# A change to a kernel

A Trainium2 kernel in Tile. Each change is traced through the code before it is run; then its result is given, and at the end why.

## The inputs

From the reference program:

~~~python
D_MODEL = 1024
BATCH = 1
SEQ = 256
DEPTH = 2
CTX_LEN = 256
GRID_W = 64
N_BRANCH = 3
BRANCH_W = D_MODEL // 2
HEAD_DIM = 64
ML_HEADS = 4
ML_HEAD_DIM = BRANCH_W // ML_HEADS
ML_CHUNK = 64
GQA_HEADS = BRANCH_W // HEAD_DIM
GQA_KV_HEADS = 2
GQA_GROUP = GQA_HEADS // GQA_KV_HEADS
NA_HEADS = BRANCH_W // HEAD_DIM
NA_WIN_R = 8
NA_WIN_C = 16
Q_BLOCK = 128
ROPE_THETA = 10000.0
FFN_DIM = ((8 * D_MODEL // 3 + 127) // 128) * 128
CONV_K = 3
EPS = 1e-6
IN_SIZES = (BRANCH_W, BRANCH_W, BRANCH_W, BRANCH_W, 4 * ML_HEADS,
            GQA_HEADS * HEAD_DIM, GQA_KV_HEADS * HEAD_DIM, GQA_KV_HEADS * HEAD_DIM,
            NA_HEADS * HEAD_DIM, NA_HEADS * HEAD_DIM, NA_HEADS * HEAD_DIM,
            N_BRANCH * D_MODEL)
IN_SPLITS = tuple(sum(IN_SIZES[:i + 1]) for i in range(len(IN_SIZES) - 1))
D_IN = sum(IN_SIZES)
kernel_name = 'hybrid_mlstm_gqa_natten_dit_block'
~~~

The reference program's inputs, by name, type and shape:

~~~text
x: float32 [1, 256, 1024]
c: float32 [1, 1024]
ctx: float32 [1, 256, 1024]
c_ctx: float32 [1024]
w_mod: float32 [2, 1024, 6144]
b_mod: float32 [2, 6144]
g_pre_mix: float32 [2, 1024]
g_post_mix: float32 [2, 1024]
g_pre_ffn: float32 [2, 1024]
g_post_ffn: float32 [2, 1024]
w_in: float32 [2, 1024, 7440]
b_ml_gates: float32 [2, 16]
g_ml_out: float32 [2, 512]
g_q: float32 [2, 64]
g_k: float32 [2, 64]
na_rpb: float32 [2, 8, 15, 31]
w_branch: float32 [2, 3, 512, 1024]
w_out: float32 [2, 1024, 1024]
w_up: float32 [2, 1024, 5632]
conv_w: float32 [2, 3, 5632]
conv_b: float32 [2, 5632]
w_down: float32 [2, 2816, 1024]
~~~

## The kernel

This version passes the check below. Parts that the changes do not touch are left out, as marked.

~~~python
from collections import deque
import numpy as np
import concourse.bass as bass
import concourse.tile as tile
from concourse import mybir
F32 = mybir.dt.float32
F32R = mybir.dt.float32r
BF16 = mybir.dt.bfloat16
I32 = mybir.dt.int32
ACTF = mybir.ActivationFunctionType
ALU = mybir.AluOpType
AX = mybir.AxisListType
D = 1024
DEPTH = 2
SEQ = 256
CTX = 256
GRID_W = 64
FFN = 2816
NFT = FFN // 128
EPS = 1e-6
BIG = 1e30
C_MQ, C_MK, C_MV, C_MO, C_A, C_NQ, C_NK, C_NV, C_ZG = 0, 512, 1024, 1536, 2048, 2832, 3344, 3856, 4368
ML, GA, NA = 0, 1, 2
CTXS, LATS = 0, 1
KEYS = ("sh1", "sc1", "ga1", "sh2", "sc2", "ga2")
class Raw:
    def __init__(self, src, kk, n, early=False):
        self.early = early
        self.src, self.kk, self.n, self.tile, self.left = src, kk, n, None, 0
class Piece:
    def __init__(self, raw, emit, k0=0, kn=0, split=True, pre=None, side=1, need=None, share=None):
        self.raw, self.emit, self.k0, self.kn, self.split = raw, emit, k0, kn, split
        self.pre, self.side, self.need = pre, side, need
        self.hi = self.lo = None
        self.hold = False
        self.share = share
        if raw:
            raw.left += 1
class Builder:
    def __init__(self, tc, A, out):
        self.tc, self.nc, self.A, self.out = tc, tc.nc, A, out
        self.prog = []
        self.side = deque()
        self.st = {}
        self.pend = []
        self.later = []
    def pools(self, ctx):
        tc = self.tc
        mk = lambda name, bufs, **kw: ctx.enter_context(tc.tile_pool(name=name, bufs=bufs, **kw))
        self.p_const = mk("const", 1)
        self.p_raw = mk("raw", 6)
        self.p_w = mk("w", 4)
        self.p_u = mk("u", 1)
        self.free = [f"u{i}" for i in range(8)]
        self.held = {}
        self.p_t = mk("t", 15)
        self.p_s = mk("s", 24)
        self.p_sb = mk("sb", 7)
        self.p_l = mk("lay", 1)
        self.p_ps = mk("ps", 4, space=bass.MemoryType.PSUM)
        self.p_pt = mk("pt", 4, space=bass.MemoryType.PSUM)
    def u(self, shape, dt=F32, name="u"):
        n = 1
        for d in shape[1:]:
            n *= d
        assert n <= 2112
        if not self.free:
            raise RuntimeError(f"no slot for {name}: " + str([t[1].name for t in self.held.values()]))
        tag = self.free.pop(0)
        t = self.p_u.tile(shape, dt, tag=tag, name=name)
        self.held[id(t)] = (tag, t)
        return t
    def u_free(self, *tiles):
        for t in tiles:
            self.free.append(self.held.pop(id(t))[0])
    def t(self, shape=(128, 512), dt=F32, name="t"):
        return self.p_t.tile(list(shape), dt, tag="t", name=name)
    def sm(self, shape, dt=F32, name="sm"):
        n = 1
        for d in shape[1:]:
            n *= d
        return self.p_s.tile(list(shape), dt, tag="s", name=name) if n <= 16 else self.p_sb.tile(
            list(shape), dt, tag="sb", name=name)
    def bank(self, main=True, name="bank"):
        if main:
            return self.p_ps.tile([128, 512], F32, tag="m", name=name)
        return self.p_pt.tile([128, 512], F32, tag="s", name=name)
    def const(self, shape, dt=F32, name="c"):
        return self.p_const.tile(list(shape), dt, tag=name, name=name)
    def rsqrt(self, y, v, mul):
        nc = self.nc
        n = v.shape[1]
        a = self.sm([128, n], name="rs_a")
        if n > 2:
            b = self.sm([128, n], name="rs_b")
            nc.vector.tensor_scalar(a, v, mul, EPS, op0=ALU.mult, op1=ALU.add)
            nc.vector.tensor_scalar(y.bitcast(I32), a.bitcast(I32), 1, None, op0=ALU.logical_shift_right)
            nc.vector.tensor_scalar(y.bitcast(I32), y.bitcast(I32), -1, 0x5F3759DF, op0=ALU.mult, op1=ALU.add)
            for _ in range(3):
                nc.vector.tensor_tensor(b, y, y, op=ALU.mult)
                nc.vector.scalar_tensor_tensor(b, b, -0.5, a, op0=ALU.mult, op1=ALU.mult)
                nc.vector.scalar_tensor_tensor(y, b, 1.5, y, op0=ALU.add, op1=ALU.mult)
            return
        nc.gpsimd.tensor_scalar(a, v, mul, EPS, op0=ALU.mult, op1=ALU.add)
        nc.gpsimd.tensor_tensor(y, a, self.mhalf.to_broadcast(list(v.shape)), op=ALU.pow)
    def load_consts(self):
        nc, A = self.nc, self.A
        cv = self.const([128, 8, 2], name="cv")
        nc.sync.dma_start(out=cv, in_=A["cvec"])
        self.x0 = {LATS: self.u([128, 2, 1024], name="x"), CTXS: self.u([128, 2, 1024], name="x")}
        nc.sync.dma_start(out=self.x0[LATS], in_=A["x"].rearrange("(i p) d -> p i d", p=128))
        nc.sync.dma_start(out=self.x0[CTXS], in_=A["ctx"].rearrange("(i p) d -> p i d", p=128))
        self.SC = self.const([128, 8, 34], name="SC")
        nc.vector.memset(self.SC, 0.0)
        nc.scalar.activation(out=self.SC[:, :, 2:4], in_=cv, func=ACTF.Silu)
        self.I = self.const([128, 128], name="ident")
        self.bcol = self.const([128, DEPTH, 6, 8], name="bcol")
        self.gcol = self.const([128, DEPTH, 4, 8], name="gcol")
        for t, n in ((self.I, "ident"), (self.bcol, "bcol"), (self.gcol, "gcol")):
            nc.gpsimd.dma_start(out=t, in_=A[n])
        self.J = self.const([128, 128], name="rev")
        self.SH = self.const([128, 128], name="shf")
        self.E8 = self.const([128, 8], name="e8")
        self.POS = self.const([128, 2, 128], name="pos")
        self.HThi = self.const([128, 8, 512], F32R, name="HThi")
        self.HTlo = self.const([128, 8, 512], F32R, name="HTlo")
        self.mhalf = self.const([128, 1], name="mhalf")
        nc.gpsimd.memset(self.mhalf, -0.5)
        one = self.const([128, 1], name="one")
        nc.gpsimd.memset(one, 1.0)
        self.ONE = one.to_broadcast([128, 512])
        for l in range(DEPTH):
            self.st[l, "cw"] = self.const([128, 2 * NFT, 4], name=f"cw{l}")
    def load_consts2(self):
        nc, A = self.nc, self.A
        for t, n in ((self.J, "rev"), (self.SH, "shf"), (self.E8, "e8"), (self.POS, "pos")):
            nc.gpsimd.dma_start(out=t, in_=A[n])
        for l in range(DEPTH):
            nc.gpsimd.dma_start(out=self.st[l, "cw"], in_=A["conv"][l])
    def run(self):
        nc = self.nc
        prog = self.prog
        raws = []
        for p in prog:
            if p.raw and (not raws or raws[-1] is not p.raw):
                raws.append(p.raw)
        state = {"raw": 0, "live": 0, "split": 0}
        RB = 6
        def dma():
            while state["raw"] < len(raws):
                r = raws[state["raw"]]
                if r.early and self.free:
                    r.tile = self.u([128, r.kk, r.n], name="raw")
                elif state["live"] < RB:
                    r.early = False
                    r.tile = self.p_raw.tile([128, r.kk, r.n], F32, tag="raw", name="raw")
                    state["live"] += 1
                else:
                    break
                nc.sync.dma_start(out=r.tile, in_=r.src)
                state["raw"] += 1
        def use(p):
            p.raw.left -= 1
            if p.raw.left == 0:
                if p.raw.early:
                    self.u_free(p.raw.tile)
                else:
                    state["live"] -= 1
                dma()
        def split(p):
            if not p.split:
                return
            p.hi = self.p_w.tile([128, p.kn, p.raw.n], F32R, tag="hi", name="whi")
            p.lo = self.p_w.tile([128, p.kn, p.raw.n], F32R, tag="lo", name="wlo")
            src = p.raw.tile[:, p.k0:p.k0 + p.kn, :]
            nc.scalar.copy(p.hi, src)
            nc.vector.tensor_tensor(p.lo, src, p.hi.bitcast(F32), op=ALU.subtract)
            use(p)
        dma()
        ahead = 0
        for i, p in enumerate(prog):
            if i and prog[i].split and state["split"] > i:
                ahead -= 1
            if p.hold:
# ... lines 185 to 191 left out
                p.then()
            while state["split"] < len(prog) and state["split"] <= i + 6:
                q = prog[state["split"]]
                if q.hold and state["split"] > i:
# ... lines 196 to 211 left out
            else:
                p.emit(p.raw.tile)
                use(p)
            for f in later:
# ... lines 216 to 218 left out
    def flush(self):
        while self.later:
            self.later.pop(0)()
    def step(self):
        while self.side:
            try:
                next(self.side[0])
                return
            except StopIteration:
                self.side.popleft()
    def add_side(self, g, key=None):
        if key:
            self.st[key] = g
        self.side.append(g)
        return g
    def finish(self, *keys):
        for key in keys:
            g = self.st.pop(key, None)
            while g is not None and g in self.side:
                self.step()
    def drain(self):
        while self.side:
            for _ in self.side[0]:
                pass
            self.side.popleft()
    def mm3(self, out, wh, wl, xh, xl, first, last, w_stationary):
        nc = self.nc
        if w_stationary:
            prs = ((wh, xh), (wh, xl), (wl, xh))
        else:
            prs = ((xh, wh), (xh, wl), (xl, wh))
        for i, (l, r) in enumerate(prs):
            nc.tensor.matmul(out, l, r, start=first and i == 0, stop=last and i == 2)
    def block(self, src, nk, n, kind, groups, X, evac, koff=0, side=1, need=None, after=None, main=4, pair=True):
        banks = {}
        pieces = []
        for k0 in range(0, nk, 2):
            pieces.append((Raw(src[:, k0:k0 + 2, :], 2, n), k0, 0, 2))
        two = pair and kind == "wst" and groups[0][2] - groups[0][1] == 256 and len(groups) % 2 == 0
        per = 2 if two else 1
        for pi, (raw, kb, k0, kn) in enumerate(pieces):
            def emit(hi, lo, pi=pi, kb=kb, kn=kn, gis=range(len(groups))):
                xh, xl = X()
                for gi in gis:
                    g = groups[gi]
                    if pi == 0 and gi % per == 0:
                        banks[gi // per] = self.bank(gi // per < main)
                    b = banks[gi // per]
                    if two:
                        b = b[:, 256 * (gi % 2):256 * (gi % 2) + 256]
                    for k in range(kn):
                        first = pi == 0 and k == 0 and gi % per == 0
                        last = pi == len(pieces) - 1 and k == kn - 1 and gi % per == per - 1
                        kk = koff + kb + k
                        if kind == "nat":
                            self.mm3(b[:, :n], hi[:, k, :], lo[:, k, :], xh[:, kk, g * 128:(g + 1) * 128],
                                     xl[:, kk, g * 128:(g + 1) * 128], first, last, False)
                        else:
                            j, t0, t1 = g
                            self.mm3(b[:, :t1 - t0], hi[:, k, j * 128:(j + 1) * 128],
                                     lo[:, k, j * 128:(j + 1) * 128], xh[:, kk, t0:t1], xl[:, kk, t0:t1],
                                     first, last, True)
                    if pi == len(pieces) - 1 and gi % per == per - 1:
                        bb = banks[gi // per]
                        rest = [evac(groups[gi - per + 1 + x], bb[:, 256 * x:256 * x + 256] if two else bb)
                                for x in range(per)]
                        for f in rest:
                            if f:
                                f()
                if pi == len(pieces) - 1 and after and gis[-1] == len(groups) - 1:
                    after()
            self.prog.append(Piece(raw, emit, k0, kn, side=side, need=need if pi == 0 else None))
    def down_block(self, src, nk, x_of, tts, evac, pre_of=None, need=None, after=None, side=1, main=4, tail=0, mid=None,
                   hooks={}):
        banks = {}
        kept = []
        for k in range(nk):
            raw = Raw(src[:, k:k + 1, :], 1, 1024)
            def mm(ti, hf, k, hi, lo):
                if k == 0:
                    banks[ti, hf] = self.bank(2 * ti + hf < main)
                xh, xl = x_of(k, tts[ti])
                hs = slice(512 * hf, 512 * hf + 512)
                self.mm3(banks[ti, hf], hi[:, 0, hs], lo[:, 0, hs], xh, xl, k == 0, k == nk - 1, False)
                if k == nk - 1:
                    evac(ti, hf, banks[ti, hf])
            def emit(hi, lo, k=k):
                if k in hooks:
                    hooks[k]()
                late = k >= nk - tail
                if late:
                    kept.append((k, hi, lo))
                for ti in range(1 if late else len(tts)):
                    for hf in range(2):
                        mm(ti, hf, k, hi, lo)
                if k == nk - 1:
                    if late:
                        if mid:
                            mid()
                        for ti in range(1, len(tts)):
                            for hf in range(2):
                                for kk, h, w in kept:
                                    mm(ti, hf, kk, h, w)
                    if after:
                        after()
            self.prog.append(Piece(raw, emit, 0, 1, side=side, need=need if k == 0 else None,
                                   pre=(lambda k=k: pre_of(k)) if pre_of else None))
    def mod_key(self, l, key, part=None, early=False):
        nc = self.nc
        st = {}
        base = KEYS.index(key) * 1024
        src = self.A["w_mod"][l].rearrange("(k p) n -> p k n", p=128)
        out = []
        steps = [(ch, c, hf) for ch in range(2) for c in range(2) for hf in range(2) if part in (None, 2 * hf + ch)]
        for q, (ch, c, hf) in enumerate(steps):
            c0 = base + 512 * hf + 256 * ch
            raw = Raw(src[:, 4 * c:4 * c + 4, c0:c0 + 256], 4, 256, early)
            def emit(rt, q=q, c=c, ch=ch, hf=hf):
                if q == 0:
                    st["b"] = self.bank(False)
                for g in range(4):
                    w = self.SC[:, 4 * c + g, 2 - 2 * hf:34 - 2 * hf]
                    nc.tensor.matmul(st["b"][32 * g:32 * g + 32, 256 * ch:256 * ch + 256], w, rt[:, g, :],
                                     start=c == 0 and hf == steps[0][2], stop=c == 1 and hf == steps[-1][2])
                if q == len(steps) - 1:
                    pm = self.t(name="pm")
                    cs = slice(0, 512) if part is None else slice(256 * ch, 256 * ch + 256)
                    nc.vector.tensor_copy(pm[:, cs], st["b"][:, cs])
                    self.later.append(lambda: self.mod_cols(l, key, part, pm))
            out.append(Piece(raw, emit, split=False, side=int(q == 0)))
        return out
    def mod_cols(self, l, key, part, pm):
        nc = self.nc
        if (l, key) not in self.st:
            self.st[l, key] = self.p_l.tile([128, 8, 2], F32, tag=f"{key}{l}", name=f"{key}{l}")
# ... lines 354 to 372 left out
    def spread(self, first, pieces):
        body = self.prog[first:]
        del self.prog[first:]
        n, m, at = len(body), len(pieces), 0
        for i, p in enumerate(body):
            while at < m and at * n <= i * m:
                self.prog.append(pieces[at])
                at += 1
            self.prog.append(p)
        self.prog += pieces[at:]
# ... lines 383 to 398 left out
    def row_scale(self, ss, i0, n):
        v, r = self.sm([128, n], name="nv"), self.sm([128, n], name="nr")
        ssv = ss.rearrange("p (i h) -> p i h", h=2)[:, i0:i0 + n]
        self.nc.gpsimd.tensor_tensor(v, ssv[:, :, 0], ssv[:, :, 1], op=ALU.add)
        self.rsqrt(r, v, 1.0 / D)
        return r
# ... lines 405 to 423 left out
    def norm_cols(self, l, n, s, xn, js):
        for j in js:
            self.norm_scale(l, n, s, self.norm_turn(xn, j), j)
    def norm_turn(self, xn, j):
        b = self.bank(False)
        for q in range(2):
            k = 2 * j + q
            for i in range(2):
                self.nc.tensor.transpose(b[:, 256 * q + 128 * i:256 * q + 128 * i + 128],
                                         xn[i, k // 4][:, 128 * (k % 4):128 * (k % 4) + 128], self.I)
        return b
# ... lines 435 to 447 left out
    def g_norm(self, l, n, s, xt, wait=0):
        xn = self.norm_rows(xt)
        for _ in range(1 + wait):
            yield
        self.norm_cols(l, n, s, xn, (0, 1))
        yield
        self.norm_cols(l, n, s, xn, (2, 3))
        yield
    def gate_rows(self, l, n, s):
        nc = self.nc
        col = self.st[l, f"ga{n}"]
        self.gag = self.p_l.tile([128, 2, 512], F32, tag="gag", name="gag")
        for hf in range(2):
            b = self.bank(False)
            for j in range(4):
                c = col[:, 4 * hf + j, 1 - s:2 - s]
                nc.tensor.transpose(b[:, 128 * j:128 * j + 128], c.to_broadcast([128, 128]), self.I)
            nc.scalar.copy(self.gag[:, hf, :], b)
    def o_evac(self, key):
        def f(ti, hf, b):
            nc = self.nc
            st = self.st.setdefault(key, {})
            if "ss" not in st:
                st["ss"] = self.sm([128, 4], name="oss")
            jk = self.t((128, 512), BF16, name="jk")
            nc.scalar.activation(out=jk, in_=b, func=ACTF.Square, accum_out=st["ss"][:, 2 * ti + hf:2 * ti + hf + 1])
            o = self.t(name="o")
            nc.vector.tensor_tensor(o, b, self.gag[:, hf, :], op=ALU.mult)
            st[ti, hf] = o
        return f
    def resid(self, st, xt, ti, r, store=None):
        nc = self.nc
        for hf in range(2):
            xv = xt[:, ti, 512 * hf:512 * hf + 512]
            nc.vector.scalar_tensor_tensor(xv, st[ti, hf], r, xv, op0=ALU.mult, op1=ALU.add)
            if store is not None:
                nc.sync.dma_start(out=store[128 * ti:128 * ti + 128, 512 * hf:512 * hf + 512], in_=xv)
    def g_resid(self, xt, key):
        st = self.st.pop(key)
        r = self.row_scale(st["ss"], 0, 2)
        yield
        for ti in range(2):
            self.resid(st, xt, ti, r[:, ti:ti + 1])
        yield
    def load_x(self, s):
        xt = self.u([128, 2, 1024], name="x")
        src = self.A["x"] if s == LATS else self.A["ctx"]
        self.nc.gpsimd.dma_start(out=xt, in_=src.rearrange("(i p) d -> p i d", p=128))
        return xt
    def g_attend(self, units, qk, v_of, y):
# ... lines 498 to 536 left out
        def norm_transp(u, i):
            pts = res.pop(i)
            pT[i] = [transp(u, pts[par], par) for par in range(2)]
# ... lines 540 to 554 left out
        def pv(u, pTs):
            p, qt, c0, _ = u
            nkt, w = (2, 256) if qt is None else (4, 128)
            b = self.bank(False)
            for kt in range(nkt):
                for par in range(2):
                    nc.tensor.matmul(b[64 * par:64 * par + 64, 0:w], v_of(p, par, kt), pTs[par][:, w * kt:w * kt + w],
                                     start=kt == 0, stop=kt == nkt - 1)
            hi, lo = y[0][:, p, c0:c0 + w], y[1][:, p, c0:c0 + w]
            nc.scalar.copy(hi, b[:, 0:w])
            nc.vector.tensor_tensor(lo, b[:, 0:w], hi.bitcast(F32), op=ALU.subtract)
        n = len(units)
        res, pT = {}, {}
        for t in range(n + 2):
            if t >= 2:
                pv(units[t - 2], pT.pop(t - 2))
            if 1 <= t <= n:
                norm_transp(units[t - 1], t - 1)
# ... lines 573 to 575 left out
    def y_alloc(self, l, b):
        T = 512 if l == 0 else 256
        if l == 0:
            y = (self.u([128, 4, T], F32R, name="yhi"), self.u([128, 4, T], F32R, name="ylo"))
            self.st[l, "yt", b] = y
        else:
            t = self.u([128, 2, 4, T], F32R, name="y")
            y = (t[:, 0], t[:, 1])
            self.st[l, "yt", b] = (t,)
        self.st[l, "y", b] = y
        return y
    def g_na(self, l):
        st = self.st
# ... lines 589 to 591 left out
        def qk(p, par):
            rows = slice(64 * par, 64 * par + 64)
            return qT[rows, p, :], kT[rows, p, :]
        def v_of(p, par, kt):
            h = 2 * p + par
            return V[:, kt, 64 * h:64 * h + 64]
# ... lines 598 to 600 left out
        yield from self.g_attend(units, qk, v_of, y)
        self.u_free(*[st.pop((l, k)) for k in ("nq", "nk", "nv")])
    def g_gqa(self, l):
        nc, st = self.nc, self.st
        AQ, AK = st[l, "aq"], st[l, "akv"]
        qts = [0, 1, 2, 3] if l == 0 else [2, 3]
        gq = self.p_l.tile([128, 2, 64], F32, tag="gqk", name="gqk")
        nc.gpsimd.dma_start(out=gq, in_=self.A["g_qk"][l].partition_broadcast(128))
        nc.vector.tensor_scalar(gq[:, 0, :], gq[:, 0, :], -0.125, None, op0=ALU.mult)
        cs = self.p_l.tile([128, 2, 2, 64], F32, tag="cs", name="cs")
        nc.gpsimd.dma_start(out=cs, in_=self.A["cossin"])
        tab = self.p_l.tile([128, 2, 2, 2, 64], F32, tag="tab", name="tab")
        for a in range(2):
            g = gq[:, a, :]
            nc.vector.tensor_tensor(tab[:, a, 0], cs[:, 0], g.unsqueeze(1).to_broadcast([128, 2, 64]), op=ALU.mult)
            g4 = g.rearrange("p (a b c) -> p a b c", a=2, b=2)
            for i in range(2):
# ... lines 618 to 637 left out
        T = 512 if l == 0 else 256
        qT = self.u([128, 4, T], name="qT")
        kT = self.p_l.tile([128, 2, 512], F32, tag="kT", name="kT")
        kd = {}
        def rope(dst, src, nh, r, a, i):
            nc.vector.tensor_tensor(src, src, r.unsqueeze(2).to_broadcast([128, nh, 64]), op=ALU.mult)
            if i is None:
                g = gq[:, a, :].unsqueeze(1).to_broadcast([128, nh, 64])
                for d in dst:
                    nc.gpsimd.tensor_tensor(d, src, g, op=ALU.mult)
                return lambda: None
            t2 = self.t((128, nh, 4, 16), name="t2")
# ... lines 650 to 652 left out
            for bb in range(2):
                nc.gpsimd.tensor_tensor(t24[:, :, :, bb, :], s4[:, :, :, 1 - bb, :],
                                        sn[:, :, bb, :].unsqueeze(1).to_broadcast([128, nh, 2, 16]), op=ALU.mult)
            def rest():
                c = tab[:, a, 0, i, :].unsqueeze(1).to_broadcast([128, nh, 64])
                nc.vector.tensor_tensor(src, src, c, op=ALU.mult)
                for d in dst:
                    nc.vector.tensor_tensor(d, src, t2.rearrange("p h a c -> p h (a c)"), op=ALU.add)
            return rest
        left = {}
        def stage1(tt):
            i = tt - 2 if tt >= 2 else None
            left[tt] = []
            if tt in qts:
                q = AQ[:, tt, :].rearrange("p (h d) -> p h d", d=64)
                left[tt].append(rope([q], q, 8, rsv[:, tt, 0:8], 0, i))
            k = AK[:, tt, 16:144].rearrange("p (h d) -> p h d", d=64)
            kd[tt] = self.t((128, 2, 2, 64), name="kd")
            left[tt].append(rope([kd[tt][:, :, 0, :], kd[tt][:, :, 1, :]], k, 2, rsv[:, tt, 8:10], 1, i))
        def stage2(tt):
            if tt in qts:
                b = self.bank(False)
                for p in range(4):
                    nc.tensor.transpose(b[:, 128 * p:128 * p + 128], AQ[:, tt, 128 * p:128 * p + 128], self.I)
                c0 = 128 * (tt if l == 0 else tt - 2)
                nc.scalar.copy(qT[:, :, c0:c0 + 128], b.rearrange("p (a c) -> p a c", a=4))
            b = self.bank(False)
            for kv in range(2):
                nc.tensor.transpose(b[:, 128 * kv:128 * kv + 128], kd[tt][:, kv].rearrange("p a d -> p (a d)"), self.I)
            nc.vector.tensor_copy(kT[:, :, 128 * tt:128 * tt + 128], b[:, 0:256].rearrange("p (a c) -> p a c", a=2))
        for tt in range(7):
            if tt >= 3:
                stage2(tt - 3)
            if 1 <= tt <= 4:
                for f in left.pop(tt - 1):
                    f()
            if tt < 4:
                stage1(tt)
            yield
        self.u_free(st.pop((l, "aq")))
        y = self.y_alloc(l, GA)
        lo = 256 if l == 0 else 0
        def qk(p, par):
            rows = slice(64 * par, 64 * par + 64)
            return qT[rows, p, :], kT[rows, p // 2, :]
        def v_of(p, par, kt):
            return AK[:, kt, 144 + 64 * (p // 2):144 + 64 * (p // 2) + 64]
# ... lines 700 to 704 left out
    def g_gates(self, l):
        nc, st = self.nc, self.st
        AK = st[l, "akv"]
        gb = self.sm([128, 16], name="gb")
        nc.gpsimd.dma_start(out=gb, in_=self.A["gbias"][l].partition_broadcast(128))
        G = self.sm([128, 4, 16], name="G")
        nc.vector.tensor_tensor(G, AK[:, :, 0:16], gb.unsqueeze(1).to_broadcast([128, 4, 16]), op=ALU.add)
        G5 = G.rearrange("p t (d k h) -> p t d k h", d=2, k=2)
        F = self.sm([128, 4, 2, 4], name="F")
        E = self.sm([128, 4, 2, 4], name="E")
# ... lines 715 to 721 left out
        for tt in range(4):
            g = self.t((128, 2, 2, 128), name="GN")
            nc.gpsimd.memset(g, 0.0)
            for d in range(2):
                nc.gpsimd.tensor_copy(g[:, 0, d, d::32], G5[:, tt, d, 0, :])
                nc.gpsimd.tensor_copy(g[:, 1, d, d::32], F[:, tt, d, :])
            gn.append(g)
        yield
        bi, bf = self.bank(False), self.bank(False)
        for kind, b in ((0, bi), (1, bf)):
            for p in range(4):
                o = b[:, 128 * p:128 * p + 128]
                nc.tensor.matmul(o, gn[p][:, kind, 0, :], self.I, start=True, stop=False)
                nc.tensor.matmul(o, gn[p ^ 1][:, kind, 1, :], self.J, start=False, stop=True)
        B, g, M = self.t(name="B"), self.t(name="gg"), self.t(name="MM")
        nc.vector.tensor_tensor_scan(B, self.ONE, bf, 0.0, op0=ALU.mult, op1=ALU.add)
        nc.vector.tensor_tensor(g, bi, B, op=ALU.subtract)
        nc.vector.tensor_tensor_scan(M, g, g, 0.0, op0=ALU.max, op1=ALU.max)
        nc.vector.tensor_tensor(B, B, M, op=ALU.add)
        yield
        b1, b2 = self.bank(False), self.bank(False)
        for p in range(4):
            for kind, src in ((0, g), (1, B)):
                nc.tensor.matmul(b1[:, 16 * p + 8 * kind:16 * p + 8 * kind + 8], src[:, 128 * p:128 * p + 128], self.E8,
                                 start=True, stop=True)
            nc.tensor.matmul(b2[:, 128 * p:128 * p + 128], M[:, 128 * p:128 * p + 128], self.SH, start=True, stop=True)
        C = self.sm([128, 4, 2, 8], name="C")
        nc.vector.tensor_copy(C, b1[:, 0:64].rearrange("p (a b c) -> p a b c", a=4, b=2))
        cm = self.t(name="cm")
        nc.scalar.copy(cm, b2)
        yield
        b3, b4 = self.bank(False), self.bank(False)
        nc.tensor.matmul(b3[:, 0:64], self.J, C.rearrange("p a b c -> p (a b c)"), start=True, stop=True)
        for p in range(4):
            tt = p ^ 1
            nc.tensor.matmul(b4[:, 128 * tt:128 * tt + 128], cm[:, 128 * p:128 * p + 128], self.J, start=True, stop=True)
        CR = self.sm([128, 4, 2, 8], name="CR")
        nc.vector.tensor_copy(CR, b3[:, 0:64].rearrange("p (a b c) -> p a b c", a=4, b=2))
        MB = self.t(name="MB")
        nc.scalar.copy(MB, b4)
        em = self.sm([128, 4, 4, 2], name="em")
        for tt in range(4):
            nc.vector.tensor_copy(em[:, tt, :, 0], C[:, tt, 1, 0:4])
            nc.vector.tensor_copy(em[:, tt, :, 1], CR[:, tt ^ 1, 1, 4:8])
        nc.scalar.activation(out=em, in_=em, func=ACTF.Exp, scale=-1.0)
        gc = self.sm([128, 2, 4, 4], name="gc")
        for tt in range(4):
            nc.vector.tensor_copy(gc[:, 0, :, tt], C[:, tt, 0, 0:4])
            nc.vector.tensor_copy(gc[:, 1, :, tt], CR[:, tt ^ 1, 0, 4:8])
        st[l, "gates"] = (gc, em, M, MB)
        yield
    def g_mlstm(self, l):
        nc, st = self.nc, self.st
        gc, em, M, MB = st.pop((l, "gates"))
        t0 = 0 if l == 0 else 256
        tts = [0, 1, 2, 3] if l == 0 else [2, 3]
        ssH = self.sm([128, 4 * len(tts)], name="ssH")
        st[l, "ssH"] = ssH
        full = {0: ([(0, 512)], [(0, 128), (256, 512)]), 1: ([(128, 512)], [(0, 512)]),
                2: ([(256, 512)], [(256, 384)]), 3: ([(384, 512)], [(256, 512)])}
        rng = {s: tuple([(max(a, t0), b) for a, b in r if b > t0] for r in full[s]) for s in full}
        D, mb = {}, {}
        def bcast(h):
            for d in range(2):
                mb[h, d] = self.t(name="mb")
                src = (M, MB)[d]
                nc.gpsimd.partition_broadcast(mb[h, d][:, t0:512], src[32 * h:32 * h + 1, t0:512])
        def where(h, d, s, a):
            if s < 2:
                return D[h, d, s], a
            return D[h, d, 2][:, s - 2, :], a - 256
        def expo(h, dirs=(0, 1)):
            for d in dirs:
                D[h, d, 0], D[h, d, 1] = self.t(name="D0"), self.t(name="D1")
                D[h, d, 2] = self.t((128, 2, 256), name="D2")
                for s in range(4):
                    for a, b in rng[s][d]:
                        dg = 128 * s
                        segs = []
                        if a <= dg < b:
                            segs = [(a, dg, False), (dg, dg + 128, True), (dg + 128, b, False)]
                        else:
                            segs = [(a, b, False)]
                        for x, y, diag in segs:
                            if y <= x:
                                continue
                            v, o = where(h, d, s, x)
                            ov = v[:, o:o + y - x]
                            src = mb[h, d][:, x:y]
                            if diag:
                                nc.gpsimd.tensor_tensor(ov, src, self.POS[:, d, :], op=ALU.add)
                                src = ov
                            nc.scalar.activation(out=ov, in_=src, func=ACTF.Exp, scale=-1.0, bias=gc[:, d, h, s:s + 1])
                del mb[h, d]
        def weigh(h):
            bs = [self.bank(False) for _ in range(3)]
            w = 512 - t0
            for s in range(2):
                nc.tensor.matmul(bs[s][:, 0:w], kT[:, h, 128 * s:128 * s + 128], qT[:, h, 0:w], start=True, stop=True)
            for s in range(2, 4):
                nc.tensor.matmul(bs[2][:, 256 * (s - 2):256 * (s - 2) + 256], kT[:, h, 128 * s:128 * s + 128],
                                 qT[:, h, w - 256:w], start=True, stop=True)
            for s in range(4):
                for d in range(2):
                    for a, b in rng[s][d]:
                        v, o = where(h, d, s, a)
                        ov = v[:, o:o + b - a]
                        so = a - t0 if s < 2 else 256 * (s - 2) + a - 256
                        nc.vector.tensor_tensor(ov, ov, bs[min(s, 2)][:, so:so + b - a], op=ALU.mult)
        slist = {0: ([0], [0, 1]), 1: ([0, 1], [1]), 2: ([0, 1, 2], [0, 1, 2, 3]), 3: ([0, 1, 2, 3], [0, 1, 3])}
        def out(h, ti):
            tt = tts[ti]
            b = self.bank(False).rearrange("p (d e) -> p d e", d=2)
            for d in range(2):
                sl = slist[tt][d]
                for n, s in enumerate(sl):
                    v, o = where(h, d, s, 128 * tt)
                    nc.tensor.matmul(b[:, d, 0:129], v[:, o:o + 128], V[:, s, h, :], start=n == 0, stop=n == len(sl) - 1)
            r = self.sm([128, 2], name="mr")
            nc.vector.scalar_tensor_tensor(r, b[:, :, 128], -1.0, em[:, tt, h, :], op0=ALU.mult, op1=ALU.max)
            nc.vector.tensor_tensor(r, r, b[:, :, 128], op=ALU.max)
            nc.vector.reciprocal(r, r)
# ... lines 844 to 852 left out
        while (l, "mready") not in st:
            yield
        qT, kT = st[l, "mq"], st[l, "mk"]
        H = self.u([128, len(tts), 512], name="H")
        st[l, "H"] = H
        n = len(tts)
        for h in range(4):
            weigh(h)
# ... lines 861 to 866 left out
            V = st[l, "mv"]
# ... lines 868 to 875 left out
            for k in list(D):
                if k[0] == h:
                    del D[k]
        self.u_free(*[st.pop((l, k)) for k in ("mq", "mk", "mv")])
    def g_mlfin(self, l):
        nc, st = self.nc, self.st
        while (l, "oready") not in st:
            yield
        H, ssH, MO = st.pop((l, "H")), st.pop((l, "ssH")), st.pop((l, "mo"))
        n = H.shape[1]
        rs = self.sm([128, 4 * n], name="rsH")
        self.rsqrt(rs, ssH, 1.0 / 128)
        gob = self.t(name="gob")
        nc.gpsimd.dma_start(out=gob, in_=self.A["g_ml_out"][l].partition_broadcast(128))
        nc.vector.tensor_scalar(gob, gob, 0.5, None, op0=ALU.mult)
        y = self.y_alloc(l, ML)
        def prep(ti):
            Hv = H[:, ti, :].rearrange("p (h e) -> p h e", h=4)
            nc.vector.tensor_tensor(Hv, Hv, rs[:, 4 * ti:4 * ti + 4].unsqueeze(2).to_broadcast([128, 4, 128]), op=ALU.mult)
            nc.vector.scalar_tensor_tensor(MO[:, ti, :], MO[:, ti, :], 1.0, gob, op0=ALU.add, op1=ALU.mult)
            nc.vector.tensor_tensor(H[:, ti, :], H[:, ti, :], MO[:, ti, :], op=ALU.mult)
        def tr(ti):
            b = self.bank(False)
            for h in range(4):
                nc.tensor.transpose(b[:, 128 * h:128 * h + 128], H[:, ti, 128 * h:128 * h + 128], self.I)
            bv = b.rearrange("p (h t) -> p h t", h=4)
            hi, lo = y[0][:, :, 128 * ti:128 * ti + 128], y[1][:, :, 128 * ti:128 * ti + 128]
            nc.scalar.copy(hi, bv)
            nc.vector.tensor_tensor(lo, bv, hi.bitcast(F32), op=ALU.subtract)
# ... lines 905 to 912 left out
    def layer(self, l):
        nc, A, st = self.nc, self.A, self.st
        L0 = l == 0
        T = 512 if L0 else 256
        lat_all = (0, 512) if L0 else (256, 512)
        tl = [0, 1, 2, 3] if L0 else [2, 3]
        X = lambda: (self.HThi, self.HTlo)
        w_in = A["w_in"][l].rearrange("(k p) n -> p k n", p=128)
        cols = lambda c, n=512: w_in[:, :, c:c + n]
        def ev_T(key, scale):
            def f(g, b):
                j, t0, t1 = g
                if (l, key) not in st:
                    st[l, key] = self.u([128, 4, T if key in ("nq", "mq") else 512], name=key)
                off = t0 - (lat_all[0] if key in ("nq", "mq") else 0)
                o = st[l, key][:, j, off:off + t1 - t0]
                if scale is None:
                    nc.scalar.copy(o, b[:, :t1 - t0])
                else:
                    nc.scalar.mul(o, b[:, :t1 - t0], scale)
            return f
        def ev_v(key):
            def f(g, b):
                if key == "nv":
                    if (l, key) not in st:
                        st[l, key] = self.u([128, 4, 512], name=key)
                    nc.scalar.copy(st[l, key][:, g, :], b)
                else:
                    if (l, key) not in st:
                        st[l, key] = self.u([128, 4, 4, 129], name=key)
                        nc.gpsimd.memset(st[l, key][:, :, :, 128:129], 1.0)
                    nc.scalar.copy(st[l, key][:, g, :, 0:128], b.rearrange("p (h e) -> p h e", h=4))
            return f
        def ev_mo(g, b):
            if (l, "mo") not in st:
                st[l, "mo"] = self.u([128, len(tl), 512], name="mo")
            nc.scalar.activation(out=st[l, "mo"][:, g - tl[0], :], in_=b, func=ACTF.Tanh, scale=0.5)
        def ev_kv(g, b):
            if (l, "akv") not in st:
                st[l, "akv"] = self.p_l.tile([128, 4, 272], F32, tag="akv", name="akv")
            nc.scalar.copy(st[l, "akv"][:, g, :], b[:, 0:272])
        def ev_q(g, b):
            if (l, "aq") not in st:
                st[l, "aq"] = self.u([128, 4, 512], name="aq")
            nc.scalar.copy(st[l, "aq"][:, g, :], b)
        def ev_zg(br, half):
            def f(g, b):
                j, t0, t1 = g
                if (l, "sig", br, half) not in st:
                    if L0:
                        sg = self.u([128, 4, T], name="sig")
                        st[l, "sig", br, half], st[l, "sigt", br, half] = sg, sg
                    else:
                        sg = self.u([128, 8, T], name="sig")
                        st[l, "sig", br, 0], st[l, "sig", br, 1] = sg[:, 0:4], sg[:, 4:8]
                        st[l, "sigt", br, 1] = sg
                nc.scalar.activation(out=st[l, "sig", br, half][:, j, :], in_=b[:, :T], func=ACTF.Tanh, scale=0.5)
            return f
        def ev_proj(br, half, order):
            def f(g, b):
                j = g[0]
                sv = st[l, "sig", br, half][:, j, :]
                nc.vector.scalar_tensor_tensor(sv, sv, 1.0, b[:, :T], op0=ALU.add, op1=ALU.mult)
                if order == 0:
                    st[l, "acc", half] = st[l, "sig", br, half]
                    st[l, "acct", half] = st.get((l, "sigt", br, half))
                    return
                acc = st[l, "acc", half][:, j, :]
                nc.gpsimd.tensor_tensor(acc, acc, sv, op=ALU.add)
                if order == 2:
                    self.pend.append((half, j))
            return f
        def fin(half, j):
            acc = st[l, "acc", half][:, j, :]
            k = 4 * half + j
            hi = self.HThi[:, k, lat_all[0]:lat_all[1]]
            lo = self.HTlo[:, k, lat_all[0]:lat_all[1]]
            nc.scalar.mul(hi, acc, 0.5)
            nc.vector.scalar_tensor_tensor(lo, acc, 0.5, hi.bitcast(F32), op0=ALU.mult, op1=ALU.subtract)
        def fins():
            for hj in self.pend:
                fin(*hj)
                if hj[1] == 3 and st[l, "acct", hj[0]] is not None:
                    self.u_free(st[l, "acct", hj[0]])
            self.pend = []
        g4 = lambda r: [(j, r[0], r[1]) for j in range(4)]
        allT = (0, 512)
        def in_T(key, c, r, scale, **kw):
            self.block(cols(c), 8, 512, "wst", g4(r), X, ev_T(key, scale), **kw)
        def in_nat(key, c, tiles, ev, **kw):
            self.block(cols(c), 8, 512, "nat", tiles, X, ev, **kw)
        def zg(br, half, **kw):
            self.block(cols(C_ZG + 1024 * br + 512 * half), 8, 512, "wst", g4(lat_all), X, ev_zg(br, half), **kw)
        def proj(br, order, **kw):
            wb = A["w_branch"][l, br].rearrange("(k p) n -> p k n", p=128)
            for half in range(2):
                need = kw.get("need") if half == 0 else (fins if order == 2 else None)
                def after(half=half):
                    if order and (l, "sigt", br, half) in st:
                        self.u_free(st.pop((l, "sigt", br, half)))
                    if half:
                        self.u_free(*st.pop((l, "yt", br)))
                self.block(wb[:, :, 512 * half:512 * half + 512], 4, 512, "wst", [(j, 0, T) for j in range(4)],
                           lambda: st[l, "y", br], ev_proj(br, half, order), need=need, after=after)
        p0 = len(self.prog)
        in_T("nq", C_NQ, lat_all, -0.125, need=lambda: self.finish("c2l"))
        if not L0:
# ... lines 1020 to 1023 left out
        self.block(cols(C_A + 272), 8, 512, "nat", tl, X, ev_q,
                   after=lambda: (self.add_side(self.g_gqa(l), "gqa"), self.add_side(self.g_gates(l), "gates"),
                                  self.add_side(self.g_mlstm(l)), self.add_side(self.g_mlfin(l))))
        if L0:
# ... lines 1028 to 1034 left out
        if L0:
            zg(GA, 0)
            zg(GA, 1)
        in_T("mk", C_MK, allT, 128 ** -0.5)
        ready = lambda key: lambda: st.setdefault((l, key), True)
        if L0:
            proj(GA, 1, need=lambda: self.finish("gqa"))
        in_T("mq", C_MQ, lat_all, None, after=ready("mready"))
        in_nat("mv", C_MV, [0, 1, 2, 3], ev_v("mv"), after=ready("vready"))
        if not L0:
            proj(GA, 1, need=lambda: self.finish("gqa"))
        first = len(self.prog)
        zg(ML, 0)
        in_nat("mo", C_MO, tl, ev_mo, after=ready("oready"))
        zg(ML, 1)
        first, stop = self.prog[first], len(self.prog)
        proj(ML, 2, need=self.drain)
        stop = self.prog[stop]
# ... lines 1053 to 1055 left out
        else:
            last = self.mod_key(*keys.pop(), early=True)
            for p in last:
                p.side = 1
# ... lines 1060 to 1064 left out
        def x_of(k, tt):
            return self.HThi[:, k, 128 * tt:128 * tt + 128], self.HTlo[:, k, 128 * tt:128 * tt + 128]
        def chain1(s):
            st["x", s] = self.load_x(s)
            yield from self.g_resid(st["x", s], (l, "o", s))
            yield
            yield from self.g_norm(l, 2, s, st["x", s], 1)
        def tile_rows(ti):
            sv, xt = st[l, "o", LATS], st["x", LATS]
            self.resid(sv, xt, ti, self.row_scale(sv["ss"], ti, 1))
            xns[ti] = self.norm_rows(xt, (ti,))
        def tile_cols(wait):
            for _ in range(wait):
                yield
            self.norm_tile_cols(l, 2, LATS, xns[0], 0)
            yield
            yield
            self.norm_tile_cols(l, 2, LATS, xns[1], 1)
# ... lines 1083 to 1093 left out
        def ev_up(blk):
            def f(g, b):
                j, t0, t1 = g
                a = 2 * blk + j % 2
                ch = a if j < 2 else NFT + a
                n = t1 - t0
                ta = self.t((128, n), name="ta")
                nc.scalar.activation(out=ta, in_=b[:, :n], func=ACTF.Identity, scale=cw[:, ch, 1:2], bias=cw[:, ch, 3:4])
                tv = ta.rearrange("p (s t) -> p s t", t=256)
                bv = b[:, :n].rearrange("p (s t) -> p s t", t=256)
                def taps():
                    nc.vector.scalar_tensor_tensor(tv[:, :, 1:256], bv[:, :, 0:255], cw[:, ch, 0:1], tv[:, :, 1:256],
                                                   op0=ALU.mult, op1=ALU.add)
                    nc.vector.scalar_tensor_tensor(tv[:, :, 0:255], bv[:, :, 1:256], cw[:, ch, 2:3], tv[:, :, 0:255],
                                                   op0=ALU.mult, op1=ALU.add)
                    if j < 2:
                        st["ta", a] = ta
                        return
                    if (l, "h", a // 4) not in st:
                        st[l, "h", a // 4] = self.u([128, 4, T], name="hT")
                    off = t0 - lat_all[0]
                    av = st.pop(("ta", a))
                    hv = st[l, "h", a // 4][:, a % 4, off:off + n]
                    def gate():
                        nc.scalar.activation(out=ta, in_=ta, func=ACTF.Silu)
                        nc.gpsimd.tensor_tensor(hv, av, ta, op=ALU.mult)
                    self.later.append(gate)
                return taps
            return f
        wu = A["w_up"][l].rearrange("(k p) b n -> p k b n", p=128)
        def up(blk, r, **kw):
            self.block(wu[:, :, blk, :], 8, 512, "wst", g4(r), X, ev_up(blk), main=4 if blk % 2 == 0 or (L0 and blk < 2) else 0,
                       pair=L0, **kw)
# ... lines 1127 to 1131 left out
            for blk in range(2, 11):
                up(blk, (0, 512))
        else:
            self.prog += last
            for blk in range(11):
                up(blk, (256, 512), need=(lambda: self.finish("c1l")) if blk == 0 else None)
        wd = A["w_down"][l].rearrange("(k p) n -> p k n", p=128)
        xs = {}
        def pre_of(s):
            def f(k):
                c0 = 256 * s - lat_all[0]
                src = st[l, "h", k // 4][:, k % 4, c0:c0 + 256]
                xt = self.t((128, 2, 256), F32R, name="xs")
                hi, lo = xt[:, 0, :], xt[:, 1, :]
                nc.scalar.copy(hi, src)
                nc.vector.tensor_tensor(lo, src, hi.bitcast(F32), op=ALU.subtract)
                xs[s, k] = (hi, lo)
                if (k % 4 == 3 or k == NFT - 1) and s == (CTXS if L0 else LATS):
                    self.u_free(st.pop((l, "h", k // 4)))
            return f
        def x_of2(s):
            def f(k, tt):
                hi, lo = xs[s, k]
                o = 128 * (tt - 2 * s)
                return hi[:, o:o + 128], lo[:, o:o + 128]
            return f
        def chain2(s):
            yield from self.g_resid(st["x", s], (l, "f", s))
            for _ in range(2):
                yield
            yield from self.g_norm(l + 1, 1, s, st["x", s], 3)
            if s == CTXS:
                self.u_free(st.pop(("x", s)))
        def tile_out(ti):
            sv = st[l, "f", LATS]
            self.resid(sv, st["x", LATS], ti, self.row_scale(sv["ss"], ti, 1), self.out)
        if L0:
            for s in (LATS, CTXS):
                self.down_block(wd, NFT, x_of2(s), [2 * s, 2 * s + 1], self.o_evac((l, "f", s)), pre_of=pre_of(s),
                                hooks={NFT - 4: lambda s=s: self.gate_rows(l, 2, s)},
                                after=lambda s=s: self.add_side(chain2(s), "c2c" if s == CTXS else "c2l"))
        else:
            self.down_block(wd, NFT, x_of2(LATS), [2, 3], self.o_evac((l, "f", LATS)), pre_of=pre_of(LATS),
                            hooks={NFT - 8: lambda: self.gate_rows(l, 2, LATS)}, tail=4, mid=lambda: tile_out(0),
                            after=lambda: tile_out(1))
    def build(self, ctx):
        nc, A = self.nc, self.A
        self.pools(ctx)
        self.load_consts()
        xn = {}
        parts = [[p for k in ("sc1", "sh1") for p in self.mod_key(0, k, j, True)] for j in range(4)]
        def rows(s):
            def f():
                xn[s] = self.norm_rows(self.x0[s])
                self.u_free(self.x0.pop(s))
            return f
        turned = {}
        scratch = self.bank()
        def keep_awake(n):
            one = self.ONE[:, 0:128]
            for _ in range(n):
                nc.tensor.matmul(scratch[:, 0:128], one, one, start=True, stop=True)
        def awake(p, n):
            emit = p.emit
            def f(*a):
                emit(*a)
                keep_awake(n)
            p.emit = f
        def turn(j):
            def f():
                for s in (LATS, CTXS):
                    turned[s] = self.norm_turn(xn[s], j)
                self.flush()
            return f
        def scale(j):
            def f():
                for s in (LATS, CTXS):
                    self.norm_scale(0, 1, s, turned.pop(s), j)
                if j == 0:
                    keep_awake(12)
                    self.load_consts2()
            return f
        for p in parts[0][:3]:
            awake(p, 3)
        parts[0][2].need, parts[0][3].need = rows(LATS), rows(CTXS)
        self.layer(0)
        first, rest = self.prog[:4], self.prog[4:]
        self.prog = parts[0]
        for j, p in enumerate(first):
            if j == 0:
                p.need, p.then, p.hold = turn(0), scale(0), True
            self.prog.append(p)
            if j < 3:
                emit = p.emit
                p.emit = lambda hi, lo, emit=emit: emit(hi, lo, gis=(0,))
                q = Piece(None, lambda hi, lo, emit=emit: emit(hi, lo, gis=(1, 2, 3)), split=False, share=p,
                          need=turn(j + 1))
                q.then, q.hold = scale(j + 1), True
                self.prog += parts[j + 1] + [q]
        self.prog += rest
        self.layer(1)
        self.run()
        self.drain()
_OUT = (SEQ, D)
def program(tc, A, out):
    from contextlib import ExitStack
    with ExitStack() as ctx:
        b = Builder(tc, A, out)
        ctx.enter_context(tc.manual_schedule())
        b.build(ctx)
# ... lines 1242 to 1291 left out
def kernel(**inputs):
    import concourse.bacc as bacc
    from concourse.bass_utils import run_bass_kernel_spmd
    arrays = layout(inputs)
    nc = bacc.Bacc("TRN2", target_bir_lowering=False, num_devices=1)
    A = {k: nc.dram_tensor(f"in_{k}", v.shape, F32, kind="ExternalInput").ap() for k, v in arrays.items()}
    out = nc.dram_tensor("out_0", _OUT, F32, kind="ExternalOutput").ap()
    with tile.TileContext(nc) as tc:
        program(tc, A, out)
    r = run_bass_kernel_spmd(nc, [{f"in_{k}": v for k, v in arrays.items()}], core_ids=[0])
    return r.results[0]["out_0"].reshape(1, SEQ, D)
~~~

## The check

Each version is built for the chip and then run in the instruction-level simulator with its race detector on. The run must end, and the outputs must be finite and agree with the reference within bounds. A version can fail by a data race, a semaphore race, a deadlock, NaN or inf, wrong values, a read of memory that it has not written, or a refusal by the build. The simulator fills memory that was never written with NaN and refuses most reads of bytes that still belong to an earlier tile. Tile gives a tile its slot at its first write; tiles of one tag take their slots in the order in which the code first writes them, while other ready work may be reordered; a deadlock over slots is found when the kernel is built.

## Change 1, to the kernel above

~~~diff
--- before.py
+++ after.py
@@ -124,6 +124,7 @@
         self.POS = self.const([128, 2, 128], name="pos")
         self.HThi = self.const([128, 8, 512], F32R, name="HThi")
         self.HTlo = self.const([128, 8, 512], F32R, name="HTlo")
+        self.pad = self.const([128, 2048], name="pad")
         self.mhalf = self.const([128, 1], name="mhalf")
         nc.gpsimd.memset(self.mhalf, -0.5)
         one = self.const([128, 1], name="one")
@@ -785,7 +786,7 @@
             for d in range(2):
                 mb[h, d] = self.t(name="mb")
                 src = (M, MB)[d]
-                nc.gpsimd.partition_broadcast(mb[h, d][:, t0:512], src[32 * h:32 * h + 1, t0:512])
+                nc.gpsimd.dma_start(out=mb[h, d][:, t0:512], in_=src[32 * h:32 * h + 1, t0:512].to_broadcast([128, 512 - t0]))
         def where(h, d, s, a):
             if s < 2:
                 return D[h, d, s], a
~~~

### Trace

1. The diff, hunk by hunk.
 - `load_consts`: a new `self.pad = self.const([128, 2048], name="pad")`, F32, pool `const` (bufs 1), own tag `pad`, 2048*4 = 8192 bytes per partition.
 - `bcast` in `g_mlstm`: `nc.gpsimd.partition_broadcast` becomes `nc.gpsimd.dma_start`. The destination is `mb[h, d][:, t0:512]`, tag `t`. The source is one row of `M` or `MB`, expanded by `to_broadcast([128, 512 - t0])`.

2. Who writes and reads `pad`? The printed lines name it only at its creation. There is no read, so no NaN can come from it. There is also no printed write, so its only effect is on space. `const` gives every name its own tag, so `pad` shares no slot with another constant.

3. DMA shapes. With l=0, t0=0: destination [128, 512], source [1, 512] expanded to [128, 512]. With l=1, t0=256: both are [128, 256]. First trip h=0, d=0 reads row 0 of `M`; a middle trip h=2, d=0 reads row 64; the last, h=3, d=1, reads row 96 of `MB`. Rows 0, 32, 64 and 96 are the ones `g_gates` fills through `d::32`. Values and dtype match the old broadcast: F32 to F32, no cast.

4. Is the DMA legal for its memories? `M` and `MB` come from `self.t`, hence SBUF, not PSUM. `M` is written by `tensor_tensor_scan(M, g, g, ...)`, `MB` by `nc.scalar.copy(MB, b4)`. The Trainium skill's DMA page says that a source may repeat, as a broadcast, while a destination must name each element once. Here only the source has step 0 on its leading dim, and the destination names 128 separate rows. A zero step in an SBUF partition dim is a remaining risk, not a shown fault.

5. Could the DMA race? Same-queue order would not protect it, but these are Tile tiles: the write of `mb` and the later `tensor_tensor(ov, src, self.POS...)` and `activation` reads are tracked, with waits on the completion count. The source read of `M`/`MB` also precedes the release of their slots. The `t` allocation order is unchanged: `mb[h, d] = self.t(...)` stands where it did and is still written first by this instruction. No new slot cycle follows from the printed lines.

6. Does the space hold? `const` before the change: cv 64, SC 1088, ident 512, bcol 384, gcol 256, rev 512, shf 512, e8 32, pos 1024, HThi 16384, HTlo 16384, mhalf and one 32 each after padding, cw0 and cw1 704 each. Sum 38624.

7. Rotating pools. `raw`: 6 * 4096 = 24576, as the largest pieces are 2*512, 1*1024 or 4*256 floats. `w`: tags `hi` and `lo`, 4 bufs each, 8 * 4096 = 32768. `u`: eight tags of at least 8192 = 65536; `mv` at 4*4*129*4 = 8256 may widen two of them, giving about 65664. `t`: 15 * 2048 = 30720. `s`: 24 * 64 = 1536. `sb`: 7 * 256 = 1792 for [4, 16]-type tiles.

8. `lay`: twelve modulation columns of 64 = 768, gag 4096, gqk 512, cs 1024, tab 2048, kT 4096, akv 4352. Sum 16896 from printed lines; left-out lines could only add.

9. Total before: 38624 + 24576 + 32768 + 65664 + 30720 + 1536 + 1792 + 16896 = 212576. The Trainium skill's SBUF page puts trn2 at 224 KiB per partition less 16 KiB of DMA descriptor scratch, about 208 KiB, or 212992 bytes. The passing kernel has some 416 bytes left, which agrees with its passing and leaves less than one more `t` slot.

10. After: 212576 + 8192 = 220768, over 212992 by 7776 bytes. Even with `u` at exactly 65536 the excess is 7648. Nothing in the diff gives space back: the DMA uses the same `mb` tile and no pool count falls.

11. Does an unwritten tile count? A slot is bound at the first write, and `pad` has none, so a builder that reserves only bound slots would still fit. A pool that sizes itself by requested tags and shapes would not. The printed code does not settle this; the tag is requested with its full shape, which makes reservation the likelier reading. Without the scratch carveout, 220768 would also fit in 229376.

12. Weighing. The broadcast DMA appears ordered and value-preserving; its partition step of zero is a smaller risk and would also be a build matter. The foremost fault is space: the 8 KiB constant exceeds the remainder of about 0.4 KiB. The forecast is a refusal by the build for lack of SBUF, with the unwritten tile's treatment as the main doubt.

Verdict before the run: the build refuses it (chance of passing: 30 in 100).

### Result

The version was refused by the build.

~~~text
ValueError: Not enough space for pool "lay" with 16.5 kb per partition, max_allocated=0 in MemoryType.SB. There was 8.75 kb per partition left
  Pool allocated at kernel.py:49
  line 1301, in kernel: program(tc, A, out)
  line 1239, in program: with ExitStack() as ctx:
~~~

## Trying a fix

Step 10 found it: the pool "lay" asks for 16.5 kb where 8.75 kb is left, 7.75 kb short. The 8 KiB tile `pad`, which no printed line reads or writes, set this off. A repair can release that reservation; removing its line does so without shrinking a working pool.

~~~diff
--- before.py
+++ after.py
@@ -125,5 +125,4 @@
         self.HThi = self.const([128, 8, 512], F32R, name="HThi")
         self.HTlo = self.const([128, 8, 512], F32R, name="HTlo")
-        self.pad = self.const([128, 2048], name="pad")
         self.mhalf = self.const([128, 1], name="mhalf")
         nc.gpsimd.memset(self.mhalf, -0.5)
~~~

Without `pad`, 8.75 kb plus 8 KiB leaves 16.75 kb for the 16.5 kb of "lay", so the pools fit as before the change, with 0.25 kb over. The broadcast DMA stays and has not yet been tested, because the refusal came first. Its source repeats one SBUF row over 128 destination rows, which may still be refused or misread. Tile orders its write against the later reads, so a race appears less likely. Chance of passing: 77 in 100.

The patched version was refused by the build.

~~~text
AssertionError: AP partition dimension must have nonzero step
  line 1299, in kernel: with tile.TileContext(nc) as tc:
~~~

### A second try, on top of the first

The run shows that the first fault is gone: no pool is refused, and a second fault that it hid now shows. The message says "AP partition dimension must have nonzero step". In `bcast`, the change's `dma_start` takes `src[32 * h:32 * h + 1, t0:512]`, one partition of the SBUF tile `M` or `MB`, and `to_broadcast([128, 512 - t0])` stretches its partition dimension to 128 rows with step 0. Step 4 left that open as a risk. The existing `partition_broadcast(128)` DMAs read inputs in DRAM. A repair has to fill 128 rows by DMA from real partition ranges: copy the row to partition 0, then copy the filled rows onto the next equal number, from 1 up to 64. This place serves all eight broadcasts of each layer.

~~~diff
--- before.py
+++ after.py
@@ -786,5 +786,7 @@
                 mb[h, d] = self.t(name="mb")
                 src = (M, MB)[d]
-                nc.gpsimd.dma_start(out=mb[h, d][:, t0:512], in_=src[32 * h:32 * h + 1, t0:512].to_broadcast([128, 512 - t0]))
+                nc.gpsimd.dma_start(out=mb[h, d][0:1, t0:512], in_=src[32 * h:32 * h + 1, t0:512])
+                for k in (1, 2, 4, 8, 16, 32, 64):
+                    nc.gpsimd.dma_start(out=mb[h, d][k:2 * k, t0:512], in_=mb[h, d][0:k, t0:512])
         def where(h, d, s, a):
             if s < 2:
~~~

Every source and destination now steps real partitions, and 1 + 1 + 2 + 4 + 8 + 16 + 32 + 64 gives all 128 rows. Each copy reads rows that earlier DMAs wrote, so it needs their completion, which Tile tracks. No tile or byte of SBUF is added. The new risk is the count: 8 DMAs per broadcast, 64 per layer, 128 in all, with their semaphores. The values remain exact float32 copies, so a pass appears likely. Chance of passing: 85 in 100.

The patched version passed the check.

The run confirms that removing `pad` and chaining copies through real partition ranges cures both build faults; the patched version was not run on a chip. The broadcast stays a DMA, but gives up the single transfer for eight dependent ones, along with the unused reservation. "Each copy reads rows that earlier DMAs wrote" is false of the first copy in each chain, which reads the row of `M` or `MB`. "A repair has to fill 128 rows by DMA" is too strict: putting `nc.gpsimd.partition_broadcast` back would also have removed the zero step, but would have undone that hunk. No printed line needs the same mending.

## Why change 1 failed

A pool must find its whole size in what is left of SBUF, and a requested tag takes its space although no printed line writes or reads the tile: the first message shows the one, and the first try, which took out only `pad` and got past the pools, shows the other. The narrow margin had let the same pools fit before the change.

The second message gives the other rule: the partition dimension of an SBUF access pattern needs a nonzero step. Before the change, `nc.gpsimd.partition_broadcast` took a one-partition source and did the expansion itself.

On a chip. The build refuses this version, so no program exists and nothing reaches a chip.

The trace in hindsight. The foremost fault was found; steps 6 to 10 decided it, and step 8's 16896 bytes is exactly 16.5 kb.

Step 9, "some 416 bytes left": the message gives 8.75 + 8 - 16.5 = 0.25 kb, 256 bytes. Step 10, "by 7776 bytes": 7.75 kb, 7936 bytes. Step 12, "about 0.4 KiB": 0.25. The sum itself adds up; step 7's two widened `u` tags were a guess, step 6 counted printed lines only, and the limit in step 9 is known only as about 208 KiB. Step 8 is exact, so the unprinted lines added nothing to "lay".

Step 3, rows "`g_gates` fills through `d::32`": for d=1 that slice gives 1, 33, 65, 97; `MB` passes through `self.SH` and `self.J`.

The result settles step 11: the unwritten tag is reserved. Step 4 called the zero partition step "a remaining risk, not a shown fault"; the first try's run shows it as a fault that the refusal over space had hidden, a build matter as step 12 expected. The patched version passes without that step.

To carry over. When a change adds a tile with its own tag to a nearly full SBUF, add up every pool in bytes against the usable partition size, and count a requested tile even if nothing writes it. The pool that the message names may be one that did not grow. A refusal can hide a second one, so check the other hunks too: a DMA from one SBUF partition cannot be spread over many by a zero partition step.
